# A change to a kernel

A Trainium2 kernel in raw Bass. Each change is traced through the code before it is run; then its result is given, and at the end why.

## The inputs

From the reference program:

~~~python
D_MODEL = 1024
BATCH = 1
SEQ = 256
DEPTH = 2
N_MEM = 256
EPS = 1e-6
NEG_INF = -1e30
HEAD_DIM = 64
ROPE_DIM = HEAD_DIM // 4
ROPE_THETA = 500000.0
A_HEADS = 8
A_WIDTH = A_HEADS * HEAD_DIM
MOBA_BLOCK = 256
MOBA_TOPK = 3
MOBA_QCHUNK = 32
B_GROUPS = 8
B_WIDTH = B_GROUPS * HEAD_DIM
GMLP_CHUNK = 128
GLA_HEADS = 4
GLA_DK = (D_MODEL // 2) // GLA_HEADS
GLA_DV = D_MODEL // GLA_HEADS
GLA_LOWRANK = 16
GLA_TAU = 16.0
GLA_CHUNK = 64
X_HEADS = 4
X_HEAD_DIM = D_MODEL // X_HEADS
D_FF = -(-8 * D_MODEL // (3 * 256)) * 256
EV_IN = 3 * A_WIDTH + 2 * B_WIDTH
OD_IN = 2 * GLA_HEADS * GLA_DK + 2 * GLA_HEADS * GLA_DV
GRID_W = 64
CTX_LEN = 256
N_MIXERS = 3
N_HEADS = 16
N_KV_HEADS = 4
HEAD_DIM_2 = D_MODEL // N_HEADS
Q_PER_KV = N_HEADS // N_KV_HEADS
QKV_DIM = (N_HEADS + 2 * N_KV_HEADS) * HEAD_DIM_2
ATTN_SCALE = HEAD_DIM_2 ** -0.5
ROPE_THETA_2 = 10000.0
BLOCK_Q = 128
WINDOW = 128
NA_WIN_H = 8
NA_WIN_W = 16
N_GROUPS = 4
EXPERTS_PER_GROUP = 8
TOP_K_IN_GROUP = 2
def setup_inputs(seed=0):
    out = dict(first_inputs(seed))
    for name, value in second_inputs(seed + 1).items():
        if name != "x":
            out[name + "_2"] = value
    return out
def setup_inputs(seed=0):
    import zlib
    import numpy as np
    out = dict(_drawn_inputs(seed))
    spreads = {}
    factors = {'norm_mem_q': 6.74,
     'norm_mem_kv': 5.951,
     'ev_q_gain': 8.0,
     'ev_k_gain': 8.0,
     'ev_b_s': 3.166,
     'ev_ln_g': 4.764,
     'ev_ln_b': 8.0,
     'od_b_g': 8.0,
     'od_o_gain': 3.105,
     'xa_q_gain': 5.734,
     'xa_k_gain': 6.839,
     'b_ada_2': 2.804,
     'g_attn_2': 8.0,
     'sink_a_2': 8.0,
     'gq_b_2': 8.0,
     'gk_b_2': 8.0,
     'b_group_2': 21.111,
     'b_router_2': 7.339}
    for name, (base, spread) in spreads.items():
        noise = np.random.default_rng([zlib.crc32(name.encode()), seed]).standard_normal(out[name].shape)
        drawn = base * np.exp(spread * noise) if base else spread * noise
        out[name] = jnp.asarray(drawn.astype(out[name].dtype))
    for name, factor in factors.items():
        out[name] = (out[name] * factor).astype(out[name].dtype)
    return out
~~~

## The kernel

This version passes the check below. Parts that the changes do not touch are left out, as marked.

~~~python
from contextlib import ExitStack
import numpy as np
import concourse.bass as bass
from concourse import mybir
F32 = mybir.dt.float32
F32R = mybir.dt.float32r
I32 = mybir.dt.int32
U32 = mybir.dt.uint32
ALU = mybir.AluOpType
ACT = mybir.ActivationFunctionType
AX = mybir.AxisListType.X
P = 128
D = 1024
KD = D // P
# ... lines 15 to 24 left out
GL_HEADS, GL_DK, GL_DV, GL_CHUNK, GL_TAU = 4, 128, 256, 64, 16.0
# ... lines 26 to 32 left out
N_EXP, N_GRP, EXP_H = 32, 4, 512
ROWS = 64
CAP = 512
EMPTY = 4096
MODW = 6 * D
C_IDENT, C_POW, C_FIRST = 0, P, P + 32
C_TRIL, C_CHUNK, C_SAME, C_BEFORE, C_ONES = (C_FIRST + P * i for i in range(5))
C_WIN0 = C_FIRST + 5 * P
# ... lines 41 to 49 left out
C_ALL = C_ROW + ROWS
def shape_constants():
# ... lines 52 to 73 left out
    for t in range(2):
        tok = P * t + i
# ... lines 76 to 83 left out
class Tally:
    def __init__(self):
        self.made, self.seen, self.latest = {}, {}, None
    def up(self, sem, by=1):
        self.made[id(sem)] = self.made.get(id(sem), 0) + by
        self.latest = (sem, self.made[id(sem)])
        return sem, by
    def last(self):
# ... lines 92 to 94 left out
    def next(self, sem, n=1):
        self.seen[id(sem)] = self.seen.get(id(sem), 0) + n
        return sem, self.seen[id(sem)]
def build_program(nc, I, out):
    with ExitStack() as ctx:
        def sb(name, shape, dt=F32):
            return ctx.enter_context(nc.sbuf_tensor("sb_" + name, shape, dt))
        def sem(name):
            return ctx.enter_context(nc.semaphore(name))
        psum = ctx.enter_context(nc.psum_tensor("bank", [P, 8, NB], F32))
        bank = [psum[:, b, :] for b in range(8)]
        T0, T1, S0, S1 = 4, 5, 6, 7
# ... lines 107 to 113 left out
        def rnd(ap):
            return bass.AP(rounded[ap.tensor.name], ap.offset, ap.ap)
        def whole(ap):
            return rnd(ap).bitcast(F32)
        xs = sb("xs", [P, 4, D])
        bc = sb("bc", [P, 3, D])
        cst = sb("cst", [P, C_ALL])
        st = sb("st", [P, 256])
# ... lines 122 to 134 stand in the diff
        DR = {"raw": nc.dram_tensor("scratch_raw", [2, 2, MODW], F32, kind="Internal").ap(),
              "mod": nc.dram_tensor("scratch_mod", [2, 2, MODW], F32, kind="Internal").ap(),
              "tok": nc.dram_tensor("scratch_tokens", [512, D], F32, kind="Internal").ap(),
              "w": nc.dram_tensor("scratch_w", [512], F32, kind="Internal").ap(),
              "y": [nc.dram_tensor(f"scratch_y{l}", [1024, D], F32, kind="Internal").ap() for l in range(2)]}
        s = {n: sem(n) for n in (
            "act_back", "act_go", "act_step", "ctx_loaded", "bcx", "o_split", "dve_step", "e_ready",
            "es_ready", "fin_ready", "first_loaded", "first_half", "gla_dve", "h_ready", "idx_ready", "x1_loaded", "logits_read", "rows_zeroed", "in_loaded",
# ... lines 143 to 145 left out
            "y_loaded0", "y_loaded1", "y_loaded2", "y_loaded3", "y_scaled", "y_stored", "weights_ready", "weights_stored", "weights_loaded", "y_zeroed", "own_rows", "own_w", "own_full", "w_hi", "w_lo", "x_hi", "p_ready", "bc0", "bc1", "bc2", "tok_stored0", "tok_stored1",
        )}
        landed = [sem(f"landed{i}") for i in range(LAND)]
# ... lines 149 to 155 stand in the diff
            return {n: sem(f"moe{l}_{n}") for n in names}
        moe = [loop_sems(l) for l in range(2)]
        stream = []
        first = {}
        def dense(name, w, rows, cols, order=None):
            first[name] = len(stream)
            kr = rows // P
# ... lines 163 to 204 left out
        for n in range(len(stream)):
            rows = [("ada", k) for k in modulated_before.get(n, ())]
# ... lines 207 to 230 left out
        def since(engine, signal, n):
            if not (isinstance(n, int) and n <= 0):
                engine.wait_ge(signal, n)
# ... lines 234 to 268 left out
        def view(at, *dims):
            n = int(np.prod(dims))
            v = A[:, at:at + n]
            if len(dims) == 1:
                return v
            names = "abcde"[:len(dims)]
            return v.rearrange(f"p ({' '.join(names)}) -> p {' '.join(names)}", **dict(zip(names, dims)))
# ... lines 276 to 323 left out
        def row_stats(l, g, kind, heads):
            at = 64 + 8 * kind + 4 * (g % 2) if l == 0 else 12 + 4 * kind + 2 * (g % 2)
            return st[:, at:at + heads]
# ... lines 327 to 335 left out
        LO_QKV0 = ((view(10240, KD, 2 * P), 0), (hT, 0))
        def low(lo, t, k0=0, k1=KD):
            v, off = lo[t // 2] if isinstance(lo[0], tuple) else lo
# ... lines 339 to 345 stand in the diff
                     view(2 * EXP_H, EXP_H).unsqueeze(1).to_broadcast([P, 2, EXP_H]))]
        place_marks = view(1536, 2, 2, 2, ROWS)
        placed = view(3 * D, D)
        places = st[:, 72:80].rearrange("p (q s) -> p q s", s=2)
# ... lines 350 to 356 left out
        monehot = view(9648, 4, 2, N_EXP)
        mtmp = view(10032, 4, 4 * N_EXP)
        m_before, m_ones = view(10544, P), view(10672, P)
        BLK = CAP // ROWS
        mcols = [view(2 * D, 8, BLK, N_EXP), view(8192, 4, BLK, N_EXP)]
        mrow = view(11264, 8, ROWS)
# ... lines 363 to 381 left out
        STAT, RSTD = (104, 176, 192, 208), (124, 64, 200, 216)
# ... lines 383 to 422 left out
        def _(sp):
            c = Tally()
            sp.dma_start(xs[:, 0, :], I["x"][0, 0:P, :]).then_inc(s["x_loaded"], 16)
            sp.dma_start(cst[:, 0:C_FIRST], I["shape_constants"][:, 0:C_FIRST]).then_inc(s["first_loaded"], 16)
            def behind_first_weights():
                sp.dma_start(xs[:, 1, :], I["x"][0, P:2 * P, :]).then_inc(s["x1_loaded"], 16)
                sp.dma_start(cst[:, C_FIRST:], I["shape_constants"][:, C_FIRST:C_ALL]).then_inc(s["in_loaded"], 16)
                with nc.allow_non_contiguous_dma(reason="features of the condition rows by partition"):
                    for q, v in enumerate((I["c_2"][0], I["c_ctx_2"])):
                        sp.dma_start(cond[:, :, q], v.rearrange("(k p) -> p k", p=P)).then_inc(s["in_loaded"], 16)
                    sp.dma_start(posi[:], I["positions"][0].rearrange("(t p) -> p t", p=P)).then_inc(s["in_loaded"], 16)
            def load(p):
                what, n = loads[p]
                if holder[p]:
                    sp.wait_ge(s["w_used"], turn[holder[p]] + 1)
                full = ring[slot_at[p]][:]
                if what == "ada":
                    dst = full.rearrange("p (k n) -> p k n", k=KD)
                    for k0 in (0, KD // 2):
                        sp.dma_start(dst[:, k0:k0 + KD // 2, :], ada[n][:, k0:k0 + KD // 2, :]).then_inc(landed[slot_at[p]], 16)
# ... lines 443 to 445 left out
                if cols == "gu":
                    dst = full.rearrange("p (k two n) -> p k two n", k=KD, two=2)
                    for half in range(2):
                        sp.dma_start(dst[:, :, half, :], src[:, :, half, :]).then_inc(landed[slot_at[p]], 16)
                elif cols == "pair":
                    for a in range(2):
                        sp.dma_start(dst[a * HD:(a + 1) * HD, :, :], src[a]).then_inc(landed[slot_at[p]], 16)
                elif p == 0:
                    sp.dma_start(dst[:, 0:KD // 2, :], src[:, 0:KD // 2, :]).then_inc(s["first_half"], 16)
                    for k0 in (KD // 2, KD // 2 + 2):
                        sp.dma_start(dst[:, k0:k0 + 2, :], src[:, k0:k0 + 2, :]).then_inc(landed[slot_at[p]], 16)
                else:
                    for k0, k1 in halves(n):
                        sp.dma_start(dst[:, k0:k1, :], src[:, k0:k1, :]).then_inc(landed[slot_at[p]], 16)
            def experts(l):
                m = moe[l]
                w3 = I["w_gate_2"][l], I["w_up_2"][l], I["w_down_2"][l]
                def fetch(part, h, e):
# ... lines 464 to 466 left out
                    sp.dma_start(dst, src).then_inc(m[f"landed{3 * h + part}"], 16)
# ... lines 468 to 471 left out
                def pair(i, last):
                    for j in range(2):
                        e = i * 2 + j
                        if not (last and j == 1):
                            sp.wait_ge(m["pe_hidden"], e)
                            gate_and_up(1 - j, e + 1)
                        sp.wait_ge(m["pe_y_hi"], e - 1)
# ... lines 479 to 483 left out
                for used, slots in ((turn["w", n0] + 1, idle), (turn["w", n0 + 1] + 1, behind), (uses_to[l], None)):
                    sp.wait_ge(s["w_used"], used)
# ... lines 486 to 489 left out
                sp.wait_ge(s["logits_read"], l + 1)
                if l == 0:
                    fetch(0, 2, 2)
                sp.wait_ge(s["steps_ready"], l + 1)
# ... lines 494 to 500 stand in the diff
                if l == 1:
                    for row, of_down in zip(down_rows(2), range(4)):
                        sp.dma_start(row, w3[2][2].rearrange("(p k) n -> p k n", p=P)[:, of_down, :]).then_inc(m["landed8"], 16)
                sp.wait_ge(m["pe_hidden"], 1)
                gate_and_up(1, 3)
                sp.wait_ge(m["pe_hidden"], 2)
                gate_and_up(0, 4)
                if l == 0:
                    sp.wait_ge(m["pe_y_hi"], 1)
                    fetch(2, 0, 2)
                    sp.wait_ge(m["pe_y_hi"], 2)
                else:
                    sp.wait_ge(m["pe_y_hi"], 1)
                fetch(2, 1, 3)
                expert_steps(sp, less_2, pair, first=False)
                def rows(t):
                    sp.dma_start(rows_of(t), DR["y"][l][2 * t * P:2 * (t + 1) * P, :].rearrange("(p j) d -> p j d", j=2)).then_inc(s[f"y_loaded{t}"], 16)
                sp.wait_ge(s["y_stored"], 1 + 2 * l)
                rows(0)
                if l == 0:
                    sp.wait_ge(m["pe_hidden"], steps * 2 - 1)
                    load(loads_to[0])
                rows(1)
                if l == 0:
                    load(loads_to[0] + 1)
                    sp.wait_ge(s["y_stored"], 2)
                    sp.wait_ge(s["own_w"], OWN_READY)
                    rows(2)
                    rows(3)
            at = 0
            for l in range(2):
                for p in range(at, loads_to[l]):
                    if p == (loads_to[0] // 2, loads_to[0] + 2)[l]:
                        for q in range(4):
                            sp.dma_start(DR["y"][l][q * P:(q + 1) * P, :], I["shape_constants"][:, C_ALL + 512:]).then_inc(s["y_zeroed"], 16)
                    if p == LAND:
                        sp.dma_start(xs[:, 2:4, :], I["mem"][0].rearrange("(t p) d -> p t d", p=P)).then_inc(s["mem_loaded"], 16)
# ... lines 538 to 540 left out
                at = loads_to[l] + 2
                experts(l)
            for t in range(2):
                sp.wait_ge(*c.next(s["fin_ready"]))
                sp.dma_start(out[0, t * P:(t + 1) * P, :], hb[:, t, :]).then_inc(s["out_done"], 16)
            sp.wait_ge(s["out_done"], 32)
        @block.tensor
        def _(pe):
# ... lines 549 to 702 left out
            def pair_attention(l):
# ... lines 704 to 709 left out
                for g in range(n + 3):
                    if g < n:
# ... lines 712 to 714 left out
                        for part in range(2):
                            i = pairs[part % len(pairs)]
                            kind = 0 if t < 2 and part == 0 else 1
# ... lines 718 to 1021 left out
            def route(l, tiles):
# ... lines 1023 to 1044 left out
                per_tile = lambda q0, q1: bank[S0][:, q0 * N_EXP:q1 * N_EXP].rearrange("p (t e) -> p t e", e=N_EXP)
                for q in range(tiles):
                    marks = mtmp[:, q, 0:N_EXP].unsqueeze(1).to_broadcast([P, tiles - q, N_EXP])
                    pe.matmul(per_tile(q + 1, tiles + 1), rnd(m_ones), rnd(marks), start=q == 0, stop=False)
                if tiles > 1:
                    pe.matmul(per_tile(1, tiles), rnd(m_before), rnd(mtmp[:, 1:tiles, 0:N_EXP]), start=False, stop=False)
                publish(pe.matmul(per_tile(0, 1), rnd(m_before), rnd(mtmp[:, 0:1, 0:N_EXP]), start=False, stop=True), S0, "d")
                keep_running(T0, 2)
                if l == 1:
                    claim(T0)
                    claim(T1)
                    place_rows(0)
                claim(S1)
# ... lines 1058 to 1064 stand in the diff
                pe.wait_ge(m["marked"], i + 1)
                pe.sem_inc(s["passed"], 1)
                for half in range(2):
                    for t in range(2):
                        ins = pe.matmul(bank[T0 + half], place_marks[:, t, 0, :, :].rearrange("p s n -> p (s n)"), hr[:, t, half * NB:(half + 1) * NB],
                                        start=t == 0, stop=t == 1)
                    ins.then_inc(m["pe_xT"], 1)
            def turn_placed(i):
                m = moe[1]
                pe.wait_ge(m["xT"], i * 4 + 2)
                pe.sem_inc(s["passed"], 1)
                for k in range(KD):
                    ins = pe.transpose(bank[T0 + k // 4][:, k % 4 * P:(k % 4 + 1) * P], placed[:, k:D:KD], ident)
                    if k % 4 == 3:
                        ins.then_inc(m["pe_xT"], 1)
# ... lines 1080 to 1091 stand in the diff
                less_2 = steps_less_2(pe)
                steps = less_2 + 2
                for b in range(8):
                    if l == 0 or b not in (T0, T1):
                        claim(b)
                def hidden(j, h, k0, k1):
                    for k in range(k0, k1):
                        for part in range(2):
                            w = moe_home(h, part).rearrange("p (k n) -> p k n", k=KD)
                            ins = pe.matmul(bank[2 * j + part][part * ROWS:(part + 1) * ROWS, :], mxT[:, j, k, :], w[:, k, :],
# ... lines 1102 to 1104 left out
                def turn_act(j, e):
                    pe.wait_ge(m["acted"], e + 1)
                    pe.sem_inc(s["passed"], 1)
                    for k in range(4):
                        ins = pe.transpose(bank[2 * j][:, k * ROWS:(k + 1) * ROWS], mact[0:ROWS, j, k:EXP_H:4], ident[0:ROWS, 0:ROWS])
                    ins.then_inc(m["pe_aT"], 1)
                def down(j, e, h, landed_down):
# ... lines 1112 to 1114 left out
                    for part in ("lo", "hi"):
                        since(pe, m[f"y_{part}"], e)
# ... lines 1117 to 1121 left out
                                ins.then_inc(m[f"pe_y_{part}"], 1)
                def pair(i, last):
                    for j in range(2):
# ... lines 1125 to 1139 stand in the diff
                            down(1 - j, e - 1, *down_home(l, i if j else i - 1, 1 - j))
                def own_products(steps):
                    w = own_tables(l)[3]
                    for t in range(2):
                        for j in range(2):
                            if t == 0:
                                pe.wait_ge(s["own_w"], OWN_READY + j + 1 if l else 3 + j)
                            for half, part in ((1, "hi"), (0, "lo")):
                                if t == 1 - l and (l or j == 0):
                                    pe.wait_ge(m[f"y_{part}"], steps * 2 - 1 + j if l else steps * 2)
                                ins = pe.matmul(bank[OWN_BANKS[l][t][half]], w[:, j, t * P:(t + 1) * P], own_rows_of(l, j)[:, half * NB:(half + 1) * NB],
# ... lines 1151 to 1157 stand in the diff
                own_products(steps)
                pe.wait_ge(m["y_lo"], steps * 2)
                pe.wait_ge(m["y_hi"], steps * 2)
# ... lines 1161 to 1171 left out
        def _(act):
# ... lines 1173 to 1175 left out
            def release(ins, b):
                ins.then_inc(*c.up(free["a"][b]))
# ... lines 1178 to 1182 left out
            def flag(sem_):
                act.wait_ge(*c.last())
                act.activation(st[:, 60:61], cst[:, 0:1], ACT.Copy).then_inc(*c.up(sem_))
            def high(b, dst, n=4):
                take(b)
                act.activation(rnd(dst), bank[b][:, 0:n * P].rearrange("p (k n) -> p k n", k=n), ACT.Copy).then_inc(*c.up(s["x_hi"]))
# ... lines 1189 to 1192 left out
            def split_first(part):
                act.wait_ge(*((s["first_half"], 16) if part == 0 else (landed[slot_at[0]], 32)))
                k0, k1 = halves(0)[part]
                act.activation(rnd(high_of(0)[:, k0:k1, :]), slot_of(0)[:, k0:k1, :], ACT.Copy).then_inc(*c.up(s["w_hi"]))
            def split(n):
# ... lines 1198 to 1201 left out
                for k0, k1 in halves(n):
                    act.activation(rnd(high_of(n)[:, k0:k1, :]), slot_of(n)[:, k0:k1, :], ACT.Copy).then_inc(*c.up(s["w_hi"]))
# ... lines 1204 to 1227 left out
            def modulated_block(n, b):
# ... lines 1229 to 1233 left out
                act.wait_ge(*c.last())
# ... lines 1235 to 1271 left out
            def pair_attention(l):
                steps = pair_steps(l)
                n = len(steps)
                for g in range(n + 4):
# ... lines 1276 to 1281 left out
                    if g < n:
# ... lines 1283 to 1286 left out
                        for h in range(heads):
                            a, at = h // len(pairs), h % len(pairs) * nk
# ... lines 1289 to 1390 left out
            def linear_attention():
# ... lines 1392 to 1436 left out
                for n in range(2 * GL_HEADS):
                    take(n % 4)
                    at = STAT[n // GL_HEADS] + n % GL_HEADS
                    act.activation(hb[:, n % 2, n // 2 % 4 * GL_DV:(n // 2 % 4 + 1) * GL_DV], bank[n % 4][:, 0:GL_DV], ACT.Square,
                                   accum_out=st[:, at:at + 1]).then_inc(*c.up(s["act_back"]))
# ... lines 1442 to 1489 left out
            def route(l, tiles):
                def stored(t):
                    act.wait_ge(*c.next(s["h_ready"]))
                    if l == 0:
                        act.dma_start(DR["tok"][t * P:(t + 1) * P, :], hr[:, t, :]).then_inc(s[f"tok_stored{t % 2}"], 16)
# ... lines 1495 to 1497 left out
                def turned(t):
                    for half, b in enumerate((T0, T1)):
                        copy_out(b, hT[:, 4 * half:4 * half + 4, t * P:(t + 1) * P], bank[b].rearrange("p (k n) -> p k n", k=4))
                        if t == tiles - 2 and half == 0:
                            act.activation(rnd(view(10544, 2 * P)), cst[:, C_BEFORE:C_BEFORE + 2 * P], ACT.Copy).then_inc(*c.up(s["act_step"]))
                            act.wait_ge(*c.last())
# ... lines 1504 to 1515 left out
                    turned(3)
                else:
                    turned(0)
# ... lines 1519 to 1526 stand in the diff
                        act.wait_ge(*c.next(s["act_go"]))
# ... lines 1528 to 1543 stand in the diff
                    since(act, m["my_free"], e - 1)
                    act.activation(my[0:ROWS, j, 0:NB], bank[S0][0:ROWS, :], ACT.Copy).then_inc(m["y_lo"], 1)
                def y_both(j, e):
                    act.wait_ge(m["pe_y_lo"], e + 1)
                    since(act, m["my_free"], e - 1)
                    act.activation(my[0:ROWS, j, 0:NB], bank[S0][0:ROWS, :], ACT.Copy).then_inc(m["y_lo"], 1)
                    act.wait_ge(m["pe_y_hi"], e + 1)
                    act.activation(my[0:ROWS, j, NB:2 * NB], bank[S1][ROWS:P, :], ACT.Copy).then_inc(m["y_hi"], 1)
# ... lines 1552 to 1563 stand in the diff
                            y_both(0, e - 1)
                        elif l == 0 and not (opening(i) and j == 0):
                            y_lo(1 - j, e - 1)
                        if isinstance(i, int) and i == 1 and j == 1:
# ... lines 1568 to 1570 left out
                            act.dma_start(own_wide, DR["w"].partition_broadcast(ROWS)).then_inc(s["weights_loaded"], 16)
                            act.dma_start(own_count, I["shape_constants"][0:ROWS, C_ALL:C_ALL + 512]).then_inc(s["weights_loaded"], 16)
                if l == 1:
                    rows_out(0)
                    placed_turned(0)
                act.wait_ge(*c.next(s["steps_ready"]))
                less_2 = steps_less_2(act)
                act.wait_ge(s["weights_ready"], l + 1)
                if l == 1:
                    act.wait_ge(s["weights_loaded"], 32)
# ... lines 1581 to 1587 stand in the diff
                    y_both(1, less_2 * 2 + 3)
                    split(moe_at[0])
                for t in range(2):
# ... lines 1591 to 1595 left out
            def scale_rows(tiles):
                for t in tiles:
                    act.wait_ge(*c.next(s[f"y_loaded{t}"], 16))
                    act.activation(rows_of(t)[:, 0, :], rows_of(t)[:, 0, :], ACT.Copy, scale=mwt[:, 2 * t:2 * t + 1]).then_inc(*c.up(s["y_scaled"]))
# ... lines 1600 to 1610 left out
        def _(dve):
            c = Tally()
            def step(ins):
                ins.then_inc(*c.up(s["dve_step"]))
                dve.wait_ge(*c.last())
            def settle():
                dve.wait_ge(*c.last())
            def take(b):
                dve.wait_ge(*c.next(full["d"][b]))
            def release(ins, b):
                ins.then_inc(*c.up(free["d"][b]))
            def flag(sem_):
                step(dve.tensor_copy(st[:, 61:62], cst[:, 0:1]))
                dve.tensor_copy(st[:, 62:63], cst[:, 0:1]).then_inc(*c.up(sem_))
# ... lines 1625 to 1645 left out
            def split(n, parts=(0, 1)):
                for q in parts:
# ... lines 1648 to 1650 left out
                    dve.tensor_tensor(rnd(w), w, whole(high_of(n)[:, k0:k1, :]), ALU.subtract).then_inc(*c.up(s["w_lo"]))
# ... lines 1652 to 1811 left out
            def pair_attention(l, quarters):
                steps = pair_steps(l)
                n = len(steps)
                for g in range(n + 4):
                    if g < n:
# ... lines 1817 to 1821 left out
                        if window(l, t):
                            at, mask = window(l, t)
# ... lines 1824 to 2046 left out
            def linear_attention():
# ... lines 2048 to 2083 left out
                def gated(t):
                    dve.wait_ge(*c.next(s["stat_rstd"]))
                    for h in range(GL_HEADS):
                        at = slice(h * GL_DV, (h + 1) * GL_DV)
# ... lines 2088 to 2142 left out
            def joint(l):
# ... lines 2144 to 2268 left out
                for t in tiles:
                    residual(None, [(1, t)], gates=(2, 0), u0=u0 + len(tiles) + t)
                    step(dve.tensor_copy(st[:, 63:64], cst[:, 0:1]))
                    dve.tensor_copy(st[:, 63:64], cst[:, 0:1]).then_inc(*c.up(s["act_go"]))
# ... lines 2273 to 2284 left out
            def mark(i):
                m = moe[1]
                if not (isinstance(i, int) and i == 0):
                    dve.wait_ge(m["marked"], i)
                    dve.tensor_scalar(places, places, -2.0 * ROWS, None, ALU.add).then_inc(m["places"], 1)
                    dve.wait_ge(m["places"], i)
                    dve.wait_ge(m["pe_xT"], i * 4 - 2)
                row = cst[:, C_ROW:C_ROW + ROWS].unsqueeze(1).to_broadcast([P, 8, ROWS])
                at = places.rearrange("p q s -> p (q s)").unsqueeze(2).to_broadcast([P, 8, ROWS])
                dve.tensor_tensor(place_marks.rearrange("p t j s n -> p (t j s) n"), row, at, ALU.is_equal).then_inc(m["equals"], 1)
                dve.wait_ge(m["equals"], i + 1)
                dve.tensor_tensor(place_marks[:, :, 0, :, :], place_marks[:, :, 0, :, :], place_marks[:, :, 1, :, :], ALU.add).then_inc(m["marked"], 1)
            def route(l, tiles):
# ... lines 2298 to 2300 left out
                def choose(t0, t1):
# ... lines 2302 to 2309 left out
                    if t1 == T:
                        dve.sem_inc(s["logits_read"], 1)
# ... lines 2312 to 2341 left out
                dve.tensor_tensor(rnd(mtmp[:, 0:T, 0:N_EXP]), hot[:, :, 0, :], hot[:, :, 1, :], ALU.add).then_inc(*c.up(s["marks_ready"]))
# ... lines 2343 to 2353 left out
                step(dve.tensor_tensor(past, wide(blocks, BLK + 1), cst[:, C_IOTA:C_IOTA + BLK + 1].unsqueeze(1).to_broadcast([P, J, BLK + 1]), ALU.is_ge))
                step(dve.tensor_reduce(whole_blocks, past, AX, ALU.add))
                if l == 1:
                    step(dve.tensor_scalar(places[:, :, 1], mtmp[:, 3, 64:68], float(ROWS), -float(ROWS * N_EXP), ALU.mult, ALU.add))
                    step(dve.tensor_tensor(places[:, :, 1], places[:, :, 1], rank, ALU.add))
                    step(dve.scalar_tensor_tensor(places[:, :, 0], whole_blocks, float(ROWS * (N_EXP - 1)), places[:, :, 1], ALU.mult, ALU.add))
                    step(dve.tensor_scalar(places[:, :, 1], places[:, :, 0], -float(ROWS), None, ALU.add))
                    mark(0)
                step(dve.scalar_tensor_tensor(whole_blocks, whole_blocks, -float(ROWS), rank, ALU.mult, ALU.add))
                step(dve.tensor_tensor(rnd(mrow[:, 0:J, :]), cst[:, C_ROW:C_ROW + ROWS].unsqueeze(1).to_broadcast([P, J, ROWS]), wide(whole_blocks, ROWS), ALU.is_equal))
                step(dve.tensor_tensor(value, past[:, :, 0:BLK], past[:, :, 1:BLK + 1], ALU.subtract))
                step(dve.tensor_tensor(value, value, wide(cst[:, C_ASG:C_ASG + J], BLK), ALU.mult))
                hots = monehot[:, 0:T, :, :].rearrange("p t j e -> p (t j) e")
                for half in range(2):
                    q = slice(half * T, (half + 1) * T)
# ... lines 2369 to 2375 stand in the diff
                most, n = st[:, 0:1], st[:, 1:2]
                release(dve.tensor_reduce(most, bank[S0][:, T * N_EXP:(T + 1) * N_EXP], AX, ALU.max), S0)
                settle()
                step(dve.tensor_scalar(n, most, float(ROWS), 1.0, ALU.is_gt, ALU.add))
                for k in range(2, T * P // ROWS):
                    step(dve.scalar_tensor_tensor(n, most, float(k * ROWS), n, ALU.is_gt, ALU.add))
                dve.tensor_scalar(steps_i[:], n, float(N_EXP // 2), -2.0, ALU.mult, ALU.add).then_inc(*c.up(s["steps_ready"]))
# ... lines 2383 to 2393 left out
                dve.sem_inc(s["weights_ready"], 1)
            def experts(l):
# ... lines 2396 to 2402 left out
                def y_hi(j, e):
                    dve.wait_ge(m["pe_y_hi"], e + 1)
                    since(dve, m["my_free"], e - 1)
                    if l == 0:
                        dve.tensor_copy(my[0:ROWS, j, NB:2 * NB], bank[S1][ROWS:P, :]).then_inc(m["y_hi"], 1)
                        return
                    dve.tensor_tensor(my[0:ROWS, j, NB:2 * NB], bank[S1][ROWS:P, :], bc[ROWS:P, 2, NB:2 * NB], ALU.mult).then_inc(m["y_hi"], 1)
# ... lines 2410 to 2421 left out
                        dve.tensor_copy(mup[0:ROWS, j, :], bank[2 * j + 1][ROWS:P, :]).then_inc(m["up"], 1)
# ... lines 2423 to 2439 left out
                def gated_own(j, e):
                    to = own_rows_of(0, j)
                    for half, part in enumerate(("lo", "hi")):
                        dve.wait_ge(m[f"y_{part}"], e + 1)
                        at = slice(half * NB, (half + 1) * NB)
# ... lines 2445 to 2459 left out
                added = lambda: dve.tensor_copy(st[:, 62:63], cst[:, 0:1]).then_inc(*c.up(s["act_go"]))
# ... lines 2461 to 2528 left out
        def experts(pool, c, step, l):
            m = moe[l]
            tiles = 4 - 2 * l
            if l == 0:
                for q in range(2):
                    pool.wait_ge(*c.next(s[f"tok_stored{q}"], 16 * tiles // 2))
# ... lines 2535 to 2563 stand in the diff
                own = last and l == 1
                if last:
# ... lines 2566 to 2573 stand in the diff
                    if l == 0 and last and j == 1:
                        pool.sem_inc(s["y_stored"], 1)
                        for t in range(2):
                            pool.wait_ge(s[f"y_loaded{t}"], 16)
# ... lines 2578 to 2585 stand in the diff
            steps = less_2 + 2
            expert_steps(pool, less_2, pair)
            if l == 0:
                pool.wait_ge(m["acted"], steps * 2)
                pool.sem_inc(s["passed"], 1)
# ... lines 2591 to 2594 left out
            pool.sem_inc(s["y_stored"], 1)
        @block.gpsimd
        def _(pool):
            c = Tally()
            def step(ins):
                ins.then_inc(*c.up(s["pool_step"]))
                pool.wait_ge(*c.last())
            def fill(slot, *rows):
                at = 0
                for row in rows:
                    n = row.shape[-1]
                    pool.dma_start(bc[:, slot, at:at + n], row.partition_broadcast(P)).then_inc(s[f"bc{slot}"], 16)
                    at += n
            def norms(n=2):
                for i in range(n):
                    pool.wait_ge(*c.next(s["ms_ready"]))
                    pool.tensor_tensor(st[:, 8 + i:9 + i], st[:, 4 + i:5 + i], cst[:, C_POW:C_POW + 1], ALU.pow).then_inc(*c.up(s["rstd_ready"]))
            def normed(n=2):
                pool.wait_ge(*c.next(s["h_ready"], n))
            def stats(*groups, places=None):
                for i, g in enumerate(groups):
                    q = places[i] if places else 0
                    pool.wait_ge(*c.next(s["stat_ready"]))
                    pool.tensor_tensor(st[:, RSTD[q]:RSTD[q] + g], st[:, STAT[q]:STAT[q] + g], cst[:, C_POW:C_POW + g], ALU.pow).then_inc(*c.up(s["stat_rstd"]))
            def mod(l, which, k):
                return dr_mod[l, which, k * D:(k + 1) * D]
            def modulation(l):
                step(pool.memset(mod_g, 1.0))
                step(pool.memset(mod_one, 0.0))
                for q in range(2):
                    pool.dma_start(mod_b[48 * q:48 * q + 48, :], I["b_ada_2"][l].rearrange("(m c) -> m c", c=P)).then_inc(s["fix_loaded"], 16)
                    for name, k in (("g_attn_2", 1), ("g_ffn_2", 4)):
                        at = 48 * q + 8 * k
                        pool.dma_start(mod_g[at:at + 8, :], I[name][l].rearrange("(m c) -> m c", c=P)).then_inc(s["fix_loaded"], 16)
                        pool.dma_start(mod_one[at:at + 8, :], I["shape_constants"][0:8, C_ONES:C_ONES + P]).then_inc(s["fix_loaded"], 16)
                for q in range(2):
                    pool.wait_ge(s[f"raw_stored{q}"], 32 * 6 * (l + 1))
                pool.dma_start(mod_v, DR["raw"][l].rearrange("q (m c) -> (q m) c", c=P)).then_inc(s["fix_loaded"], 16)
# ... lines 2633 to 2744 left out
~~~

## The check

Each version is built for the chip and then run in the instruction-level simulator with its race detector on. The run must end, and the outputs must be finite and agree with the reference within bounds. A version can fail by a data race, a semaphore race, a deadlock, NaN or inf, wrong values, a read of memory that it has not written, or a refusal by the build. The simulator fills memory that was never written with NaN and refuses most reads of bytes that still belong to an earlier tile.

## Change 1, to the kernel above

~~~diff
--- before.py
+++ after.py
@@ -122,13 +122,13 @@
         ropec = sb("ropec", [P, 2, 2, 8])
         posi = sb("posi", [P, 2], I32)
         spare = sb("spare", [P, NB])
-        idx = spare[0:ROWS, :].bitcast(U32).rearrange("p (a b) -> p a b", a=2)
+        idx = spare[:, :].bitcast(U32).rearrange("p (a b) -> p a b", a=2)
         silu_s = sb("silu", [P, KD, 32])
         fix = sb("fix", [P, 2, P])
         mod_raw = spare[:, 0:2 * P].rearrange("p (b c) -> p b c", b=2)
         mod_v, mod_b = spare[0:96, 2 * P:3 * P], spare[0:96, 3 * P:4 * P]
         mod_g, mod_one = fix[0:96, 0, :], fix[0:96, 1, :]
-        pick = sb("pick", [ROWS, 2, 2], U32)
+        pick = sb("pick", [P, 2, 2], U32)
         steps_i = sb("steps_i", [P, 1], I32)
         ident = cst[:, C_IDENT:C_IDENT + P]
         hTf = hT[:].rearrange("p a b -> p (a b)")
@@ -149,7 +149,7 @@
         readers = [("a", b) for b in (0, 1, 2, 3, T0, T1, S0, S1)] + [("d", b) for b in range(8)]
         full, free = ({r: {b: sem(f"{what}_{r}{b}") for q, b in readers if q == r} for r in "ad"} for what in ("full", "free"))
         def loop_sems(l):
-            by_rows = ["places", "equals", "marked"] if l else ["rows0", "rows1", "picked_in"]
+            by_rows = ["places", "equals", "marked"] if l else ["rows", "picked_in"]
             names = ["landed%d" % q for q in range(SLOTS + 2 + l)] + by_rows + [
                 "stored0", "stored1", "pe_hidden", "pe_xT", "pe_aT", "pe_y_lo", "pe_y_hi",
                 "xT", "silu", "up", "acted", "aT", "y_lo", "y_hi", "my_free", "picked_out"]
@@ -339,7 +339,7 @@
             if len(v.shape) == 4:
                 return v[:, t // 2, k0:k1, t % 2 * P:(t % 2 + 1) * P]
             return v[:, k0:min(k1, v.shape[1]), (off + t) * P:(off + t + 1) * P]
-        mx = view(0, 2, D)
+        mx = view(0, D)
         mxT = view(2048, 2, KD, ROWS)
         act_home = [(view(4096, 2, EXP_H), view(5120, 2, EXP_H // P, ROWS), view(3072, 2, EXP_H)),
                     (view(0, EXP_H).unsqueeze(1).to_broadcast([P, 2, EXP_H]), view(EXP_H, 2, EXP_H // P, ROWS),
@@ -494,7 +494,7 @@
                 less_2 = steps_less_2(sp)
                 steps = less_2 + 2
                 if l == 0:
-                    sp.wait_ge(m["rows0"], 16)
+                    sp.wait_ge(m["rows"], 16)
                 else:
                     fetch(0, 2, 2)
                 fetch(1, 2, 2)
@@ -1058,7 +1058,8 @@
                 for q in range(2 * tiles):
                     if q % tiles == 0:
                         pe.wait_ge(*c.next(s["marks_ready"]))
-                    ins = pe.matmul(bank[S1][0:ROWS, 0:BLK * N_EXP], rnd(mrow[:, q, :]), rnd(mcols[l][:, q, :, :]), start=q == 0, stop=q == 2 * tiles - 1)
+                    twice = mrow[:, q, :].unsqueeze(1).to_broadcast([P, 2, ROWS])
+                    ins = pe.matmul(bank[S1][:, 0:BLK * N_EXP], rnd(twice), rnd(mcols[l][:, q, :, :]), start=q == 0, stop=q == 2 * tiles - 1)
                 publish(ins, S1, "d")
             def place_rows(i):
                 m = moe[1]
@@ -1080,12 +1081,13 @@
             def experts(l):
                 m = moe[l]
                 mact, mactT = act_home[l][0:2]
-                def turn_rows(j, e, landed_rows):
-                    pe.wait_ge(m[f"rows{j}"], landed_rows * 16)
+                def turn_gathered(i):
+                    pe.wait_ge(m["rows"], (i + 1) * 16)
                     pe.sem_inc(s["passed"], 1)
                     for k in range(KD):
-                        ins = pe.transpose(bank[T0 + j][:, k * ROWS:(k + 1) * ROWS], mx[0:ROWS, j, k:D:KD], ident[0:ROWS, 0:ROWS])
-                    ins.then_inc(m["pe_xT"], 1)
+                        ins = pe.transpose(bank[T0 + k // 4][:, k % 4 * P:(k % 4 + 1) * P], mx[:, k:D:KD], ident)
+                        if k % 4 == 3:
+                            ins.then_inc(m["pe_xT"], 1)
                 if l == 1:
                     turn_placed(0)
                 pe.wait_ge(*c.next(s["steps_ready"]))
@@ -1125,15 +1127,15 @@
                         e = i * 2 + j
                         before = not (opening(i) and j == 0)
                         h = home(i, j)
-                        pe.wait_ge(m["xT"], i * 4 + 4 if l else e + 1)
+                        pe.wait_ge(m["xT"], i * 4 + 4 if l else i * 2 + 2)
                         for part in range(2):
                             pe.wait_ge(m[f"landed{3 * h + part}"], landing(i, j) * 16)
                         hidden(j, h, 0, KD // 2)
                         if before:
                             turn_act(1 - j, e - 1)
                         hidden(j, h, KD // 2, KD)
-                        if l == 0 and not (last and j == 1):
-                            turn_rows(1 - j, e + 1, i + 1 + j)
+                        if l == 0 and j == 1 and not last:
+                            turn_gathered(i + 1)
                         if l == 1 and not last:
                             (place_rows, turn_placed)[j](i + 1)
                         if before:
@@ -1151,7 +1153,7 @@
                                                 start=j == 0, stop=j == 1)
                         ins.then_inc(s["own_full"], 1)
                 if l == 0:
-                    turn_rows(0, 0, 1)
+                    turn_gathered(0)
                 expert_steps(pe, less_2, pair)
                 turn_act(1, less_2 * 2 + 3)
                 down(1, less_2 * 2 + 3, 1, steps)
@@ -1519,8 +1521,8 @@
                     stored(1)
                     turned(1)
                 if l == 0:
-                    zeros = cst[:, C_WIN0:C_WIN0 + P].unsqueeze(1).to_broadcast([P, 2 * KD, P])
-                    act.activation(view(0, 2 * KD, P), zeros, ACT.Copy).then_inc(s["rows_zeroed"], 1)
+                    zeros = cst[:, C_WIN0:C_WIN0 + P].unsqueeze(1).to_broadcast([P, KD, P])
+                    act.activation(view(0, KD, P), zeros, ACT.Copy).then_inc(s["rows_zeroed"], 1)
                 for t in range(0, tiles, tiles // 2):
                     n = tiles // 2
                     for v in (st[:, 32 + 4 * t:32 + 4 * (t + n)], st[:, 48 + t:48 + t + n]):
@@ -1528,16 +1530,13 @@
                         act.activation(v, v, ACT.Exp).then_inc(*c.up(s["act_back"]))
             def experts(l):
                 m = moe[l]
-                def turned_rows(j, e):
-                    act.wait_ge(m["pe_xT"], e + 1)
-                    act.activation(mxT[:, j, :, :], bank[T0 + j][:, :].rearrange("p (k n) -> p k n", k=KD), ACT.Copy).then_inc(m["xT"], 1)
                 def rows_out(i):
                     for half in range(2):
                         act.wait_ge(m["pe_xT"], i * 4 + half + 1)
                         act.activation(placed[:, half * NB:(half + 1) * NB], bank[T0 + half], ACT.Copy).then_inc(m["xT"], 1)
                 def placed_turned(i):
                     for half in range(2):
-                        act.wait_ge(m["pe_xT"], i * 4 + half + 3)
+                        act.wait_ge(m["pe_xT"], i * 4 + half + 3 if l else i * 2 + half + 1)
                         act.activation(mxT[:, :, 4 * half:4 * half + 4, :], bank[T0 + half].rearrange("p (k j n) -> p j k n", k=4, j=2), ACT.Copy).then_inc(m["xT"], 1)
                 def y_lo(j, e):
                     act.wait_ge(m["pe_y_lo"], e + 1)
@@ -1552,12 +1551,11 @@
                 def pair(i, last):
                     for j in range(2):
                         e = i * 2 + j
-                        more = not (last and j == 1)
                         act.wait_ge(m["pe_hidden"], e + 1)
                         since(act, m["acted"], e - 1)
                         act.activation(msil[0:ROWS, j, :], bank[2 * j][0:ROWS, :], ACT.Silu).then_inc(m["silu"], 1)
-                        if l == 0 and more:
-                            turned_rows(1 - j, e + 1)
+                        if l == 0 and j == 1 and not last:
+                            placed_turned(i + 1)
                         if l == 1 and not last:
                             (rows_out, placed_turned)[j](i + 1)
                         if l == 0 and last and j == 1:
@@ -1581,7 +1579,7 @@
                 with nc.allow_non_contiguous_dma(reason="routing weights by token"):
                     act.dma_start(DR["w"].rearrange("(t p j) -> p t j", p=P, j=2), mwt[:, 0:4].rearrange("p (t j) -> p t j", j=2)).then_inc(s["weights_stored"], 16)
                 if l == 0:
-                    turned_rows(0, 0)
+                    placed_turned(0)
                 expert_steps(act, less_2, pair)
                 if l == 0:
                     scale_rows([0])
@@ -2369,7 +2367,7 @@
                     dve.tensor_tensor(rnd(mcols[l][:, q, :, :]), value[:, q, :].unsqueeze(3).to_broadcast([P, T, BLK, N_EXP]),
                                       hots[:, q, :].unsqueeze(2).to_broadcast([P, T, BLK, N_EXP]), ALU.mult).then_inc(*c.up(s["marks_ready"]))
                 take(S1)
-                release(dve.tensor_scalar(idx[:, 0, :], bank[S1][0:ROWS, 0:BLK * N_EXP], float(EMPTY), None, ALU.add), S1)
+                release(dve.tensor_scalar(idx[:, 0, :], bank[S1][:, 0:BLK * N_EXP], float(EMPTY), None, ALU.add), S1)
                 settle()
                 dve.tensor_scalar(idx[:, 1, :], idx[:, 0, :], 1, None, ALU.logical_shift_right).then_inc(*c.up(s["idx_ready"]))
                 settle()
@@ -2535,29 +2533,26 @@
             pool.wait_ge(*c.next(s["idx_ready"]))
             def apart():
                 pool.sem_inc(s["passed"], 1)
-            def column(kind, e):
-                return idx[:, kind, e:e + 1] if isinstance(e, int) else idx[:, kind, bass.ds(e, 1)]
-            def gather(j, e):
-                since(pool, m["pe_xT"], e - 1)
+            def column(kind, e, half=0):
+                of_half = idx[half * ROWS:(half + 1) * ROWS, kind, :]
+                return of_half[:, e:e + 1] if isinstance(e, int) else of_half[:, bass.ds(e, 1)]
+            def gather(i):
+                since(pool, m["pe_xT"], i * 2)
                 apart()
-                if isinstance(e, int):
-                    pool.sem_inc(m["picked_in"], 1)
-                    at = column(1, e)
-                else:
-                    pool.tensor_copy(pick[:, 0, j:j + 1], column(1, e)).then_inc(m["picked_in"], 1)
-                    pool.wait_ge(m["picked_in"], e + 1)
-                    apart()
-                    at = pick[:, 0, j:j + 1]
-                pool.indirect_dma_start(out=mx[0:ROWS, j, :], out_offset=None, in_=DR["tok"],
-                                        in_offset=bass.IndirectOffsetOnAxis(ap=at, axis=0),
-                                        bounds_check=tiles * P - 1, oob_is_err=False).then_inc(m[f"rows{j}"], 16)
+                for half in range(2):
+                    pool.tensor_copy(pick[half * ROWS:(half + 1) * ROWS, 0, 0:1], column(1, i * 2 + half, half)).then_inc(m["picked_in"], 1)
+                pool.wait_ge(m["picked_in"], i * 2 + 2)
+                apart()
+                pool.indirect_dma_start(out=mx, out_offset=None, in_=DR["tok"],
+                                        in_offset=bass.IndirectOffsetOnAxis(ap=pick[:, 0, 0:1], axis=0),
+                                        bounds_check=tiles * P - 1, oob_is_err=False).then_inc(m["rows"], 16)
             def store(j, e):
-                pool.tensor_copy(pick[:, 1, j:j + 1], column(0, e)).then_inc(m["picked_out"], 1)
+                pool.tensor_copy(pick[0:ROWS, 1, j:j + 1], column(0, e)).then_inc(m["picked_out"], 1)
                 pool.wait_ge(m["picked_out"], e + 1)
                 pool.wait_ge(m["y_lo"], e + 1)
                 pool.wait_ge(m["y_hi"], e + 1)
                 apart()
-                pool.indirect_dma_start(out=DR["y"][l], out_offset=bass.IndirectOffsetOnAxis(ap=pick[:, 1, j:j + 1], axis=0),
+                pool.indirect_dma_start(out=DR["y"][l], out_offset=bass.IndirectOffsetOnAxis(ap=pick[0:ROWS, 1, j:j + 1], axis=0),
                                         in_=my[0:ROWS, j, :], in_offset=None,
                                         bounds_check=2 * tiles * P - 1, oob_is_err=False).then_inc(m[f"stored{j}"], 16)
             def pair(i, last):
@@ -2566,8 +2561,8 @@
                     for j in range(2):
                         pool.tensor_copy(own_row[:, j:j + 1], column(0, i * 2 + j)).then_inc(s["own_rows"], 1)
                 for j in range(2):
-                    if l == 0 and not last:
-                        gather(j, i * 2 + j + 2)
+                    if l == 0 and j == 0 and not last:
+                        gather(i + 1)
                     if not opening(i):
                         pool.wait_ge(m[f"stored{j}"], i * 16)
                         pool.sem_inc(m["my_free"], 1)
@@ -2578,8 +2573,7 @@
                     if not (opening(i) and j == 0) and not (own and j == 1):
                         store(1 - j, i * 2 + j - 1)
             if l == 0:
-                gather(0, 0)
-                gather(1, 1)
+                gather(0)
             pool.wait_ge(s["y_zeroed"], 64 * (l + 1))
             pool.wait_ge(*c.next(s["steps_ready"]))
             less_2 = steps_less_2(pool)
~~~

### Trace

1. Hunks in order.
- `idx` goes from 64 to 128 partitions of `spare`, `pick` from 64 to 128 partitions.
- Semaphores `rows0`, `rows1` become `rows`.
- `mx` goes from A columns 0:2048 to 0:1024.
- SP waits on `rows`.
- The routing matmul doubles its stationary operand and fills all partitions of S1.
- `turn_rows` becomes `turn_gathered` over T0 and T1, with new `xT` waits and call places.
- ACT zeroes 1024 columns; `turned_rows` and `more` go, and `placed_turned` serves l=0.
- DVE forms `idx` from 128 partitions.
- Pool gathers once per pair with two pick copies; `store` names `pick[0:ROWS]`.

2. Shapes of `idx`. `spare` is [128, 512] of 4 bytes, so `a=2` gives [128, 2, 256]. BLK is 512/64 = 8, so `BLK * N_EXP` is 256 and both sides of the DVE op are [128, 256]. `EMPTY` shifted right by one is 2048, above the bound 511, so empty rows are skipped as before.

3. Does another holder of `spare` lose bytes on partitions 64 to 127? `mod_raw` spans all partitions of columns 0:256. `mod_v` and `mod_b` span partitions 0:96 of columns 256:512. The old `idx` already shared these columns with them on partitions 0:63, and their accesses that reach partitions 64 and up span both halves in one instruction, so the same order covers the new partitions. Whether `own_wide` or `own_count` uses `spare[ROWS:P]` stands in left-out lines. No printed line shows it.

4. Routing matmul. `twice` is [128, 2, 64] with a zero step, 128 stationary columns; column 64a + r equals `mrow[:, q, r]`. Output partition 64a + r therefore repeats row r. The moving side is 256 columns, 1 KiB of fp32, inside one bank. `claim(S1)` precedes it, and `start=q == 0` clears all four quadrants that it writes. Is a stationary operand with two free dimensions legal? The SBUF page of the Trainium skill says an operand has a start address and step/count pairs, with partitions from dim 0 alone. `twice` steps partitions only in dim 0. A 4-byte operand does not use fast weight load, so its step limits do not arise. A stricter shape test in the builder cannot be seen, which is a residual risk.

5. Who writes `mx` before the first transpose? ACT zeroes `view(0, KD, P)`, that is A[:, 0:1024] on all 128 partitions, exactly `mx`. Skipped rows thus hold zeros at first, and later a stale finite row. The pool wait on `rows_zeroed` is not printed. Columns 1024:2048 are no longer zeroed; in the printed lines only the old `mx` read them at l=0. `mxT` occupies 2048:3072 and the l=0 activations start at 3072.

6. Pool, `gather(0)`. `since(..., 0)` is empty. Copies go to `pick[0:64,0,0]` from column 0 and `pick[64:128,0,0]` from `idx[64:128,1,1]`. These are legal SBUF operands with equal partitions on both sides. `picked_in` reaches 2, and the wait is 2. The DMA reads 128 offsets and raises `rows` to 16. Both `tok_stored` waits precede it. `gather(1)` waits for `pe_xT` 2, picks to 4, and ends with `rows` 32. Middle trip i=5: `gather(6)` waits for 12, `picked_in` 14, `rows` 112.

7. Can the copies overwrite `pick` while the earlier DMA reads its offsets? `pe_xT >= 2i` comes from `turn_gathered(i-1)`, which waited for `rows >= 16i`. The GPSIMD DMA has then landed in full, so both `pick` and `mx` are free. Only one gather is in flight, so `rows` counts cannot mix between transfers. SP's wait for 16 is met only by the first gather's complete set.

8. PE, first trip. The claims cover T0 and T1 at l=0 before `turn_gathered(0)`. Eight transposes of [128, 128] fill 512 columns in each of T0 and T1; `pe_xT` rises at k=3 and k=7, to 2. ACT's `placed_turned(0)` waits for 1, then 2. Source column k·128 + j·64 + n goes to `mxT[:, j, k, n]`, the same feature p·8 + k as before, with expert j in half j. `xT` becomes 2.

9. PE pair 0: both j wait for `xT >= 2`. After `hidden(1)`, `turn_gathered(1)` writes T0 and T1. ACT's reads of both ended at `xT` 2, so there is no bank conflict. `pe_xT` becomes 4. Pair i waits for 2i+2: pair 1 for 4, pair 6 for 14, each delivered by `placed_turned(i)` with waits 2i+1 and 2i+2.

10. Does `placed_turned(i+1)` overwrite `mxT` while `hidden` reads it? It now writes both halves at once. It sits at j=1 after `pe_hidden >= 2i+2`, and PE completes matmuls in program order; the `pe_xT` increments also follow both `hidden` calls. The write is safe.

11. Possible circular wait: Pool issues `gather(i+1)` at j=0, before any store of pair i. It needs `turn_gathered(i)`, which PE ran in pair i-1. PE's `turn_gathered(i+1)` stands ahead of `down(0, 2i)`. It needs that gather and `xT` 2i+2. Pool may afterwards block on the store of expert 2i-1. That needs PE's down in pair i, j=0, and ACT's `y_lo` there; both come before the j=1 turn. ACT at j=1 runs silu, `placed_turned`, then `y_lo(0, 2i)`; PE runs turn, then down, in the same order. No cycle closes.

12. Last trip: PE has `j == 1 and not last`, ACT the same, Pool `j == 0 and not last`. With S pairs there are S gathers, S turns and S placements. `own_products` comes after the loop, when the last `xT` wait has already freed T0 and T1. Removed name `more`: no printed line uses it later. `rows0` and `rows1` have no printed user left.

13. l=1: `placed_turned` keeps i·4 + half + 3, the PE wait keeps i·4 + 4, and `gather` is not called. `store` and `own_row` use half 0, partitions 0:64, whose values are unchanged. `pick` keeps 16 bytes per partition, so space does not grow.

14. Weighing: the riskiest new access is the double-half write of `mxT`, closed by `act.wait_ge(m["pe_hidden"], e + 1)` at j=1. The single `mx` buffer is closed by `since(pool, m["pe_xT"], i * 2)`. What remains is the form of the `twice` operand in the builder and the unseen tenants of `spare`. The forecast is a pass.

Verdict before the run: it passes the check (chance of passing: 80 in 100).

### Result

The version was refused by the build.

~~~text
AssertionError: matmul: the stationary operand (lhsT) lowers to [[12288, 128], [0, 2], [1, 64]], which must be a [K, M] pattern with exactly one free dimension (got 3 dims including the partition dim); slice or rearrange lhsT so its free dims merge (the compiler back end: "RHS AP can only have one free dimension")
  line 2736, in kernel: build_program(nc, aps, out)
  line 547, in build_program: @block.tensor
  line 1171, in _: route(l, 4 - 2 * l)
  line 1062, in route: ins = pe.matmul(bank[S1][:, 0:BLK * N_EXP], rnd(twice), rnd(mcols[l][:, q, :, :]), start=q == 0, stop=q == 2 * tiles - 1)
~~~

## Trying a fix

The build refuses the routing matmul at line 1062. Its stationary operand `rnd(twice)` lowers to [[12288, 128], [0, 2], [1, 64]]: 128 partitions, then two free dimensions, where one is allowed. The change's `unsqueeze(1).to_broadcast([P, 2, ROWS])` adds the zero step, which cannot merge with the run of 64. Step 4 raised this form only as a residual risk. A repair can put the same 64 rows of indices on both halves of `idx` with a stationary operand of one free dimension. The plain `mrow[:, q, :]` supplies that; DVE can then form each half of `idx` from S1's partitions 0:64, as `mup[0:ROWS]` is already copied from `bank[2 * j + 1][ROWS:P, :]`. Storing `mrow` twice would need columns whose tenants are not printed.

~~~diff
--- before.py
+++ after.py
@@ -1059,6 +1059,5 @@
                     if q % tiles == 0:
                         pe.wait_ge(*c.next(s["marks_ready"]))
-                    twice = mrow[:, q, :].unsqueeze(1).to_broadcast([P, 2, ROWS])
-                    ins = pe.matmul(bank[S1][:, 0:BLK * N_EXP], rnd(twice), rnd(mcols[l][:, q, :, :]), start=q == 0, stop=q == 2 * tiles - 1)
+                    ins = pe.matmul(bank[S1][0:ROWS, 0:BLK * N_EXP], rnd(mrow[:, q, :]), rnd(mcols[l][:, q, :, :]), start=q == 0, stop=q == 2 * tiles - 1)
                 publish(ins, S1, "d")
             def place_rows(i):
@@ -2368,5 +2367,6 @@
                                       hots[:, q, :].unsqueeze(2).to_broadcast([P, T, BLK, N_EXP]), ALU.mult).then_inc(*c.up(s["marks_ready"]))
                 take(S1)
-                release(dve.tensor_scalar(idx[:, 0, :], bank[S1][:, 0:BLK * N_EXP], float(EMPTY), None, ALU.add), S1)
+                step(dve.tensor_scalar(idx[ROWS:P, 0, :], bank[S1][0:ROWS, 0:BLK * N_EXP], float(EMPTY), None, ALU.add))
+                release(dve.tensor_scalar(idx[0:ROWS, 0, :], bank[S1][0:ROWS, 0:BLK * N_EXP], float(EMPTY), None, ALU.add), S1)
                 settle()
                 dve.tensor_scalar(idx[:, 1, :], idx[:, 0, :], 1, None, ALU.logical_shift_right).then_inc(*c.up(s["idx_ready"]))
~~~

The matmul is again the accepted form with 64 stationary columns. Both DVE writes finish before the shift reads all 128 partitions: `step` waits for the first, `settle` for the second, and S1 is released only by the later read. The new risk is a write from partitions 0:64 to 64:128, the reverse of a printed copy. Unseen tenants of `spare` and of the freed columns could still hide a second fault, but a pass is more likely. Chance of passing: 77 in 100.

The patched version failed with a data race.

~~~text
RaceCondition: Serialization hazard (Pool instruction with Q7 core 4 reading SBUF partitions 64-79 then Pool instruction with Q7 core 0 reading SBUF partitions 64-79): the earlier instruction completes at semaphore $211 >= 16 and engine Pool has only waited for $211 >= 0 when the current instruction issues; two Q7 cores both reading, or both writing, the same 16 SBUF partitions at the same time can corrupt data and hang the Pool engine (seen on trn2 hardware). Make the Pool engine wait for the earlier instruction's completion before it issues the current one.
Earlier instruction:
[cut]
~~~

### A second try, on top of the first

The build now accepts the routing matmul, so the first fault is gone; a second one that it hid shows. The message names a Pool instruction whose core 4 reads partitions 64-79, completing at $211 >= 16, and a later one whose core 0 reads the same partitions; Pool waited for $211 >= 0. The text is cut before naming either. Cores are counted from an operand's start partition, so the change's copy for `half` 1, starting at `idx[64]`, puts core 0 on partitions 64-79. An instruction over 128 partitions puts core 4 there. Every Pool copy must start at partition 0. If DVE stores the upper half one column early, one copy of 128 partitions picks both steps, with no wait needed per earlier instruction.

~~~diff
--- before.py
+++ after.py
@@ -2367,5 +2367,7 @@
                                       hots[:, q, :].unsqueeze(2).to_broadcast([P, T, BLK, N_EXP]), ALU.mult).then_inc(*c.up(s["marks_ready"]))
                 take(S1)
-                step(dve.tensor_scalar(idx[ROWS:P, 0, :], bank[S1][0:ROWS, 0:BLK * N_EXP], float(EMPTY), None, ALU.add))
+                end = BLK * N_EXP - 1
+                step(dve.tensor_scalar(idx[ROWS:P, 0, 0:end], bank[S1][0:ROWS, 1:end + 1], float(EMPTY), None, ALU.add))
+                step(dve.tensor_scalar(idx[ROWS:P, 0, end:end + 1], bank[S1][0:ROWS, end:end + 1], float(EMPTY), None, ALU.add))
                 release(dve.tensor_scalar(idx[0:ROWS, 0, :], bank[S1][0:ROWS, 0:BLK * N_EXP], float(EMPTY), None, ALU.add), S1)
                 settle()
@@ -2534,13 +2536,12 @@
             def apart():
                 pool.sem_inc(s["passed"], 1)
-            def column(kind, e, half=0):
-                of_half = idx[half * ROWS:(half + 1) * ROWS, kind, :]
-                return of_half[:, e:e + 1] if isinstance(e, int) else of_half[:, bass.ds(e, 1)]
+            def column(kind, e, rows=ROWS):
+                of_rows = idx[0:rows, kind, :]
+                return of_rows[:, e:e + 1] if isinstance(e, int) else of_rows[:, bass.ds(e, 1)]
             def gather(i):
                 since(pool, m["pe_xT"], i * 2)
                 apart()
-                for half in range(2):
-                    pool.tensor_copy(pick[half * ROWS:(half + 1) * ROWS, 0, 0:1], column(1, i * 2 + half, half)).then_inc(m["picked_in"], 1)
-                pool.wait_ge(m["picked_in"], i * 2 + 2)
+                pool.tensor_copy(pick[:, 0, 0:1], column(1, i * 2, P)).then_inc(m["picked_in"], 1)
+                pool.wait_ge(m["picked_in"], i + 1)
                 apart()
                 pool.indirect_dma_start(out=mx, out_offset=None, in_=DR["tok"],
~~~

Column 2i now holds step 2i on partitions 0:64 and step 2i+1 on 64:128, so one copy starting at partition 0 fills `pick`, and core 4 alone serves partitions 64-79. `picked_in` rises once per gather, matching the wait for i + 1. The last column of the upper half is written separately, so the shift reads only written bytes. An off-by-one in the shifted columns, or a tenant in left-out lines, remains the risk; a pass is likelier. Chance of passing: 77 in 100.

The patched version passed the check.

The pass confirms both cures for the check; the patched version was not run on a chip. The cut message names neither Pool instruction; the pass points to the pick copy as the later one and leaves the earlier one open. The patch gives up the doubled matmul output and writes the upper half of `idx` with two DVE instructions of its own, also at l=1, where `gather` is not called. The second try's "Every Pool copy must start at partition 0" is too strong: the message also accepts a wait for the earlier instruction's completion.

## Why change 1 failed

The deciding rule comes from the build's message: a stationary operand has one free dimension. The old `rnd(mrow[:, q, :])` kept to it. The second fault's rule is that Pool counts cores from an operand's start partition, and, by the Trainium skill's GPSIMD Engine Reference, consecutive Pool instructions are no barrier between cores. The printed pick copies started at partition 0 before the change, so each core kept its own partitions.

On a chip. The build refuses this version, so no program exists and nothing reaches a chip.

The trace in hindsight. Step 4 went wrong. It asked whether two free dimensions are legal for a stationary operand and answered with the SBUF page's general form of start address and step/count pairs. That form covers compute operands at large and does not show that the stationary load takes every such pattern. It left a stricter test as a residual risk, and step 14 still forecast a pass. Step 6 went wrong as well: it called the pick copies legal because both sides name equal partitions. It did not count the cores from the start partition, so it missed that the copy at partition 64 moves core 0 onto partitions that an instruction starting at partition 0 and reaching them gives to core 4.

To carry over. When a change broadcasts or reshapes the stationary operand of a matmul, write out its lowered step and count pairs and check that the free dimensions merge into one; a zero step in front of a unit-step run does not. When it starts a Pool instruction at a new partition, count the cores from there and compare them with the earlier Pool instructions on the same partitions whose completion Pool has not waited for.
